# A change to a kernel

A Trainium2 kernel in Tile for eight cores. Each change is traced through the code before it is run; then its result is given, and at the end why.

## The inputs

From the reference program:

~~~python
D_MODEL = 2048
BATCH = 1
SEQ = 256
DEPTH = 1
CTX_LEN = 256
GRID_W = 64
D_CONV = D_MODEL // 2
CONV_WIDTH = 31
CONV_PAD = (CONV_WIDTH - 1) // 2
D_HGRN = D_MODEL // 2
HGRN_HEAD_DIM = 128
HGRN_HEADS = D_HGRN // HGRN_HEAD_DIM
HGRN_CHUNK = 64
D_FF = 4 * D_MODEL
N_MOD = 6
EPS = 1e-6
D_IN = 5 * D_HGRN + 2 * D_CONV + 2 * D_MODEL
kernel_name = 'hybrid_conformer_hgrn2_diffusion_block'
_drawn_inputs = setup_float32
def setup_float32(seed: int = 0) -> dict:
    key = jax.random.key(0)
    ks = jax.random.split(key, 24)
    f32 = jnp.float32
    def nrm(k, shape, scale):
        return jax.random.normal(k, shape, f32) * scale
    def gain(k, shape):
        return 1.0 + 0.05 * jax.random.normal(k, shape, f32)
    return {
        'x': nrm(ks[0], (BATCH, SEQ, D_MODEL), 1.0),
        'c': nrm(ks[1], (BATCH, D_MODEL), 1.0),
        'ctx': nrm(ks[2], (BATCH, CTX_LEN, D_MODEL), 1.0),
        'c_ctx': nrm(ks[3], (D_MODEL,), 1.0),
        'w_mod': nrm(ks[4], (DEPTH, D_MODEL, N_MOD * D_MODEL), 0.5 * D_MODEL ** -0.5),
        'b_mod': nrm(ks[5], (DEPTH, N_MOD * D_MODEL), 0.02),
        'norm_pre_mix': gain(ks[6], (DEPTH, D_MODEL)),
        'norm_post_mix': gain(ks[7], (DEPTH, D_MODEL)),
        'norm_pre_mlp': gain(ks[8], (DEPTH, D_MODEL)),
        'norm_post_mlp': gain(ks[9], (DEPTH, D_MODEL)),
        'w_in': nrm(ks[10], (DEPTH, D_MODEL, D_IN), D_MODEL ** -0.5),
        'conv_dw_w': nrm(ks[11], (DEPTH, CONV_WIDTH, D_CONV), CONV_WIDTH ** -0.5),
        'conv_dw_b': nrm(ks[12], (DEPTH, D_CONV), 0.02),
        'conv_ln_g': gain(ks[13], (DEPTH, D_CONV)),
        'conv_ln_b': nrm(ks[14], (DEPTH, D_CONV), 0.02),
        'conv_pw_w': nrm(ks[15], (DEPTH, D_CONV, D_MODEL), D_CONV ** -0.5),
        'hgrn_lb_logits': nrm(ks[16], (2, DEPTH + 1, D_HGRN), 0.5),
        'hgrn_norm_g': gain(ks[17], (DEPTH, D_HGRN)),
        'hgrn_out_w': nrm(ks[18], (DEPTH, D_HGRN, D_MODEL), D_HGRN ** -0.5),
        'w_out': nrm(ks[19], (DEPTH, D_MODEL, D_MODEL), D_MODEL ** -0.5),
        'mlp_w1': nrm(ks[20], (DEPTH, D_MODEL, D_FF), D_MODEL ** -0.5),
        'mlp_w2': nrm(ks[21], (DEPTH, D_FF, D_MODEL), D_FF ** -0.5),
    }
def setup_float32(seed=0):
    import zlib
    import numpy as np
    out = dict(_drawn_inputs(seed))
    spreads = {}
    factors = {'ctx': 5.557,
     'c_ctx': 6.981,
     'norm_pre_mix': 3.022,
     'norm_post_mix': 3.584,
     'norm_pre_mlp': 3.554,
     'norm_post_mlp': 3.82,
     'conv_dw_b': 20.792,
     'conv_ln_g': 23.655,
     'conv_ln_b': 61.48,
     'hgrn_lb_logits': 6.371,
     'hgrn_norm_g': 5.442}
    for name, (base, spread) in spreads.items():
        noise = np.random.default_rng([zlib.crc32(name.encode()), seed]).standard_normal(out[name].shape)
        drawn = base * np.exp(spread * noise) if base else spread * noise
        out[name] = __import__('jax').numpy.asarray(drawn.astype(out[name].dtype))
    for name, factor in factors.items():
        out[name] = (out[name] * factor).astype(out[name].dtype)
    return out
def setup_inputs():
    return {k: jnp.asarray(v).astype(jnp.bfloat16) for k, v in setup_float32(0).items()}
~~~

## The kernel

This version passes the check below. Parts that the changes do not touch are left out, as marked.

~~~python
import ml_dtypes
import numpy as np
from concourse import bass, mybir
BF = mybir.dt.bfloat16
F32 = mybir.dt.float32
U16 = mybir.dt.uint16
ALU = mybir.AluOpType
AF = mybir.ActivationFunctionType
ET = mybir.EngineType
GROUPS = [list(range(8))]
EPS = 1e-6
LEVELS = (1, 2, 4, 8, 16, 32, 64)
def input_shard_spec():
    return {}
def _constants():
    p = np.arange(128)
    ident = np.eye(128)
    stacked = (p[:, None] % 64 == np.arange(64)[None, :]).astype(float)
    masks = [ident]
    for b in LEVELS:
        masks.append(((p[:, None] // (2 * b) == p[None, :] // (2 * b)) & (p[:, None] // b != p[None, :] // b)).astype(float))
    sel = np.zeros((128, 2, 32))
    for h in range(2):
        sel[p, h, h * 16 + p % 16] = 1.0
    same = (p[:, None] % 16 == p[None, :] % 16).astype(float)
    cat = lambda parts: np.concatenate(parts, 1).astype(ml_dtypes.bfloat16)
    return cat([ident, stacked]), cat(masks), cat([sel.reshape(128, 64), same])
def kernel(tc, ins, outs):
    nc = tc.nc
    with tc.manual_schedule(engines={ET.PE, ET.Activation, ET.DVE, ET.SP}):
        _body(tc, nc, ins, outs[0])
def _body(tc, nc, ins, out):
    v, s, g, pe, sp = nc.vector, nc.scalar, nc.gpsimd, nc.tensor, nc.sync
    tabs = [nc.inline_tensor(t, name=f"tab{n}") for n, t in enumerate(_constants())]
    x, ctx = ins["x"], ins["ctx"]
    w_mod, w_in = ins["w_mod"], ins["w_in"]
    with (
        tc.sbuf_pool(name="w", bufs=1) as wp,
        tc.sbuf_pool(name="a", bufs=1) as ap,
        tc.psum_pool(name="ps", bufs=6) as pp,
    ):
        def ps(name, shape=(128, 512), dt=F32, tag="p"):
            return pp.tile(list(shape), dt, name=name, tag=tag, **({} if tag == "p" else {"bufs": 1}))
        KB = 1024
        place = {}
        def region(start, *names):
            at = start
            for nm, size in names:
                place[nm] = at
                at += size
        region(0, ("Tf", 2 * KB), ("Tr", 2 * KB), *[(f"T{z}{2 << n}", max(32, 1024 >> n)) for n in range(7) for z in "fr"],
               ("sg_ff0", KB), ("sg_fb0", KB), ("sg_ff1", KB), ("sg_fb1", KB),
               ("fc0", KB), ("fc1", KB), ("ec0", KB), ("ec1", KB), ("kc0", KB), ("kc1", KB),
               *[(f"XY{n}", KB) for n in range(10)])
        region(64 * KB, ("fa0", 4 * KB), ("fa1", 4 * KB))
        region(72 * KB, ("t1", 2 * KB), ("t2", 2 * KB))
        region(40 * KB, ("ym0", 4 * KB), ("ym1", 4 * KB))
        region(76 * KB, ("ys0", 4 * KB), ("ys1", 4 * KB), ("at0", 2 * KB), ("at1", 2 * KB))
        region(108 * KB, ("sqj", 4 * KB), ("sqd", 4 * KB))
        region(124 * KB, ("ht", 16 * KB))
        region(124 * KB, ("vec", 4 * KB), ("wide0", 3 * KB), ("x10", KB), ("x11", KB), ("h20", KB), ("h21", KB), ("yg0", KB),
               ("yg1", KB), ("wide3", KB), ("rl", 2 * KB))
        def sb(name, shape, dt=F32, **kw):
            if name in place:
                return wp.tile(list(shape), dt, name=name, offset=place[name])
            return ap.tile(list(shape), dt, name=name, **kw)
        def gather(dst, src, stream):
            with tc.collective(replica_groups=GROUPS, shared_outs=[dst[:]], sems=1, stream=stream) as cc:
                inc = cc.remote_dma_broadcast_einops(dst[:], src, remote_sem=cc.sems[0], repeat="R p f -> S p R f")
                cc.wait_inc(cc.sems[0], inc, acquire=[dst[:]])
        ra = sb("ra", [32, 128], BF)
        s.dma_start(out=ra[0:16, :], in_=ins["c"][0, :].rearrange("(a b) -> a b", b=128))
        s.dma_start(out=ra[16:32, :], in_=ins["c_ctx"][:].rearrange("(a b) -> a b", b=128))
        ct0 = sb("ct0", [128, 192], BF)
        s.dma_start(out=ct0[:], in_=tabs[0][:, :])
# ... lines 76 to 78 left out
        sel, same = ct[:, 0:64].rearrange("p (j t) -> p j t", j=2), ct[:, 64:192]
        xr = wp.tile([128, 4, 2048], BF, name="xr", offset=0)
        wm1 = wp.tile([128, 16, 512], BF, name="wm1", offset=16 * KB)
        wi = {}
        off = 32 * KB
        for nm, wdt in (("ff", 128), ("fb", 128), ("q", 128), ("i", 128), ("cg", 128), ("cv", 128), ("g", 128),
                        ("gc", 256), ("gh", 256)):
            wi[nm] = wp.tile([128, 16, wdt], BF, name="wi_" + nm, offset=off)
            off += 16 * wdt * 2
        wm2 = wp.tile([128, 16, 768], BF, name="wm2", offset=76 * KB)
        wm3 = wp.tile([128, 16, 256], BF, name="wm3", offset=100 * KB)
        wpw = wp.tile([128, 8, 256], BF, name="wpw", offset=108 * KB)
        wo = wp.tile([128, 8, 256], BF, name="wo", offset=112 * KB)
        wout = wp.tile([128, 2, 2048], BF, name="wout", offset=116 * KB)
        sync = mybir.DependencyInfo(mybir.DependencyClass.Sync, mybir.DependencyReason.DATA)
        chain = []
        def load(out_, in_, after=None, lag=None):
            d = sp.dma_start(out=out_, in_=in_).ins
            if after is not None:
                tc.add_manual_dep(d, after.name, sync)
            if lag is not None:
                tc.add_manual_dep(d, chain[-lag].name, sync)
            chain.append(d)
        def load_k(out_, in_, parts, between=0, **kw):
            step = out_.shape[1] // parts
            for n in range(parts):
                load(out_[:, n * step:(n + 1) * step, :], in_[:, n * step:(n + 1) * step, :], **kw)
                if between:
                    fill(between)
        for t in range(2):
            load(xr[:, t, :], x[0, t * 128:t * 128 + 128, :])
        pid = sp.partition_id()
        def wmod_cols(chunk):
            return w_mod[0, :, bass.ds(pid * 256 + chunk * 2048, 256)].rearrange("(k p) n -> p k n", p=128)
        offs = {"i": 0, "ff": 1024, "fb": 2048, "q": 3072, "g": 4096}
        def load_wi(nm, parts=2, **kw):
            t = wi[nm]
            if nm in offs:
                load_k(t, w_in[0, :, bass.ds(pid * 128 + offs[nm], 128)].rearrange("(k p) n -> p k n", p=128), parts, **kw)
            elif nm in ("cv", "cg"):
                base = 5120 if nm == "cv" else 6144
                for h in range(2):
                    load(t[:, :, h * 64:(h + 1) * 64],
                         w_in[0, :, bass.ds(pid * 64 + base + h * 512, 64)].rearrange("(k p) n -> p k n", p=128),
                         lag=kw["lag"])
            else:
                base = 7168 if nm == "gc" else 9216
                load_k(t, w_in[0, :, bass.ds(pid * 256 + base, 256)].rearrange("(k p) n -> p k n", p=128), parts, **kw)
# ... lines 127 to 129 left out
        def load_mod_rows(dst, h):
            sp.dma_start(out=dst, in_=rowed(ins["b_mod"][0, bass.ds(pid * 256 + h * 2048, 256)]))
        def load_gain_rows(dst, nm):
            sp.dma_start(out=dst, in_=rowed(ins[nm][0, bass.ds(pid * 256, 256)]))
# ... lines 134 to 136 left out
        for h in range(2):
            for kh in range(2):
                load(wm1[:, kh * 8:kh * 8 + 8, h * 256:(h + 1) * 256], wmod_cols(h)[:, kh * 8:kh * 8 + 8, :])
        rb = sb("rb", [28, 128], BF)
        v.memset(rb[:], 0.0)
        cw = ins["conv_dw_w"]
        hh, hv = bass.ds(pid * 64, 64), bass.ds(pid * 64 + 512, 64)
        small = [lambda: sp.dma_start(out=rb[23:27, :],
                                      in_=ins["hgrn_lb_logits"][:, :, bass.ds(pid * 128, 128)].rearrange("a b n -> (a b) n")),
                 lambda: sp.dma_start(out=rb[0:16, 0:64], in_=cw[0, 0:31:2, hh]),
                 lambda: sp.dma_start(out=rb[0:15, 64:128], in_=cw[0, 1:31:2, hh]),
                 lambda: sp.dma_start(out=rb[16:20, 64:128], in_=cw[0, 12:19:2, hv]),
                 lambda: sp.dma_start(out=rb[16:19, 0:64], in_=cw[0, 13:18:2, hv])]
        for n, nm in enumerate(("conv_dw_b", "conv_ln_g", "conv_ln_b")):
            small.append(lambda n=n, nm=nm: sp.dma_start(out=rb[20 + n:21 + n, 0:64], in_=ins[nm][0:1, hh]))
            small.append(lambda n=n, nm=nm: sp.dma_start(out=rb[20 + n:21 + n, 64:128], in_=ins[nm][0:1, hv]))
        small.append(lambda: sp.dma_start(out=rb[27:28, :], in_=ins["hgrn_norm_g"][0:1, bass.ds(pid * 128, 128)]))
        for h in range(4):
            small.append(lambda h=h: load_mod_rows(rbn[2 + 2 * h:4 + 2 * h, :], 2 + h))
        for n, nm in enumerate(("norm_post_mix", "norm_pre_mlp", "norm_post_mlp")):
            small.append(lambda n=n, nm=nm: load_gain_rows(rbn[10 + 2 * n:12 + 2 * n, :], nm))
        def fill(n):
            for _ in range(min(n, len(small))):
                small.pop(0)()
        gcw = w_in[0, :, bass.ds(pid * 256 + 7168, 256)].rearrange("(k p) n -> p k n", p=128)
        for n in range(4):
            load(wi["gc"][:, n * 4:n * 4 + 4, :], gcw[:, n * 4:n * 4 + 4, :], lag=4)
            fill(2)
        mhalf = sb("mhalf", [128, 2])
        v.memset(mhalf[:], -0.5)
        epst = sb("epst", [128, 1])
        v.memset(epst[:], EPS)
        g8 = sb("g8", [128, 4, 2])
        v.memset(g8[:], 1.0)
        warm = sb("warm", [128, 1])
        s.activation(warm[:], epst[:], AF.Sigmoid)
        rst = sb("rst", [128, 4])
        ssq = sb("ssq", [128, 2, 4])
        dg = sb("dg", [128, 4, 128], BF)
        junk = sb("junk", [128, 256], BF)
        sqj = sb("sqj", [128, 1024], BF)
        sqd = sb("sqd", [128, 1024], BF)
        def square_sum(t):
            v.scalar_tensor_tensor(sqd[:], xr[:, t, 0:1024], 1.0, xr[:, t, 0:1024], ALU.mult, ALU.mult,
                                   accum_out=ssq[:, 0, t:t + 1])
            s.activation(sqj[:], xr[:, t, 1024:2048], AF.Square, accum_out=ssq[:, 1, t:t + 1])
        def token_scale(w):
            sl = slice(2 * w, 2 * w + 2)
            v.tensor_tensor(rst[:, sl], ssq[:, 0, sl], ssq[:, 1, sl], ALU.add)
            v.tensor_scalar(rst[:, sl], rst[:, sl], 1.0 / 2048, EPS, ALU.mult, ALU.add)
            last = g.tensor_tensor(rst[:, sl], rst[:, sl], mhalf[:, 0:2], ALU.pow)
            for t in (2 * w, 2 * w + 1):
                v.tensor_scalar(dg[:, t, :], ident, rst[:, t:t + 1], None, ALU.mult)
            return last.ins
        square_sum(0)
        pc = ps("pc", (128, 32), BF)
        pe.transpose(pc[:], ra[:], ident[0:32, 0:32])
        sgc_ = sb("sgc_", [128, 32])
# ... lines 195 to 204 left out
        v.tensor_copy(cm1[:], prm[:])
        pm = ps("pm", (128, 2, 2, 2))
        def mod1(h):
            for b in range(2):
                for k in range(16):
                    pe.matmul(pm[:, h, b, :], lhsT=wm1[:, k, h * 256 + b * 128:h * 256 + b * 128 + 128], rhs=sct[:, k, :],
                              start=k == 0, stop=k == 15)
# ... lines 212 to 214 left out
        def transpose_pair(w, kp, tag="p"):
            px = ps("px", tag=tag)
            for kk in range(2):
                k = kp * 2 + kk
                for t in range(2):
                    pe.matmul(px[:, kk * 256 + t * 128:kk * 256 + (t + 1) * 128],
                              lhsT=xr[:, w * 2 + t, k * 128:(k + 1) * 128], rhs=dg[:, w * 2 + t, :], start=True, stop=True)
            return px
        xp = [transpose_pair(0, kp, "p" if kp < 5 else ("Zf", "Zr")[kp - 5]) for kp in range(4)]
        mod1(1)
        m1s = sb("m1s", [128, 2, 2, 2])
        v.tensor_tensor(m1s[:].rearrange("p h b w -> p (h b) w"), pm[:].rearrange("p h b w -> p (h b) w"),
                        cm1[:, 0:4].unsqueeze(2).to_broadcast([128, 4, 2]), ALU.add)
        v.scalar_tensor_tensor(m1s[:, 1], m1s[:, 1], 1.0, cm1[:, 4:6].unsqueeze(2).to_broadcast([128, 2, 2]),
                                          ALU.add, ALU.mult)
        mcol = sb("mcol", [128, 8, 8])
        xp += [transpose_pair(0, kp, "p" if kp < 5 else ("Zf", "Zr")[kp - 5]) for kp in range(4, 7)]
        gather(mcol, m1s[:].rearrange("p h b w -> p (h b w)"), "m1")
        mc = mcol[:].rearrange("p r (h b w) -> p r h b w", h=2, b=2)
        for t in (2, 3):
            load(xr[:, t, :], ctx[0, t % 2 * 128:t % 2 * 128 + 128, :], lag=3)
            fill(2)
        load_wi("q", lag=3, between=2)
        load_wi("ff", lag=3, between=2)
        load_wi("fb", lag=3, between=2)
        load(mk[:].rearrange("p a b -> p (a b)"), tabs[1][:, :])
        for nm in ("cg", "cv", "i", "g", "gh"):
            load_wi(nm, lag=3, between=2)
        for h in range(2):
            load(wpw[h * 64:(h + 1) * 64],
                 ins["conv_pw_w"][0, h * 512:(h + 1) * 512, bass.ds(pid * 256, 256)].rearrange("(k p) n -> p k n", p=64), lag=3)
        load(wo[:], ins["hgrn_out_w"][0, :, bass.ds(pid * 256, 256)].rearrange("(k p) n -> p k n", p=128), lag=3)
        for h in range(3):
            load_k(wm2[:, :, h * 256:(h + 1) * 256], wmod_cols(2 + h), 4, lag=4)
        load(ct[:], tabs[2][:, :])
        load_k(wout, ins["w_out"][0, bass.ds(pid * 256, 256), :].rearrange("(k p) n -> p k n", p=128), 2, lag=3)
        xo = sb("xo", [128, 2, 256], BF)
        for ch in range(8):
            sp.dma_start(out=xo[ch * 16:(ch + 1) * 16, :, :],
                         in_=x[0].rearrange("(j t) f -> t j f", j=2)[bass.ds(pid * 16, 16), :, ch * 256:(ch + 1) * 256])
        ht = sb("ht", [128, 16, 512], BF)
        def modulate_pair(px, w, kp):
            for kk in range(2):
                k = kp * 2 + kk
                sl = ht[:, k, w * 256:(w + 1) * 256]
                src_, sc_, sh_ = px[:, kk * 256:(kk + 1) * 256], mc[:, kp, 1, kk, w:w + 1], mc[:, kp, 0, kk, w:w + 1]
                if k % 2:
                    s.activation(sl, src_, AF.Identity, scale=sc_, bias=sh_)
                else:
                    v.tensor_scalar(sl, src_, sc_, sh_, ALU.mult, ALU.add)
        xp.append(transpose_pair(0, 7))
        for kp in range(8):
            modulate_pair(xp[kp], 0, kp)
# ... lines 268 to 272 left out
        with tc.issue_after(x_scaled):
# ... lines 274 to 276 left out
            g.memset(uv[:], 0.0)
        class Proj:
            def __init__(self, nm, w=0, blk=0):
                self.t, self.k, self.nm, self.w, self.blk = ps("p_" + nm), 0, nm, w, blk
            def go(self, n=16):
                for k in range(self.k, self.k + n):
                    rhs = ht[:, k, self.w * 256:(self.w + 1) * 256]
                    pe.matmul(self.t[:, 0:256], lhsT=wi[self.nm][:, k, self.blk * 128:(self.blk + 1) * 128], rhs=rhs,
                              start=k == 0, stop=k == 15)
                self.k += n
                return self.t[:, 0:256]
        gate = {nm: sb("gate_" + nm, [128, 2, 256], BF) for nm in ("gc", "gh")}
        def gates(nm, pieces):
            both = [Proj(nm, blk=b) for b in range(2)]
            for _ in range(pieces):
                for b in range(2):
                    both[b].go(16 // pieces)
            for b in range(2):
                s.activation(gate[nm][:, b, :], both[b].t[:, 0:256], AF.Sigmoid)
        gates("gc", 8)
        square_sum(2)
        square_sum(3)
        token_scale(1)
        for kp in range(8):
            modulate_pair(transpose_pair(1, kp), 1, kp)
        pr = ps("pr", (128, 28), BF)
        pe.transpose(pr[:], rb[:], ident[0:28, 0:28])
        cols = sb("cols", [128, 28])
        v.tensor_copy(cols[:], pr[:])
        lbd = sb("lbd", [128, 2])
        lb = sb("lb", [128, 2])
        olb = sb("olb", [128, 2])
        lv = cols[:, 23:27].rearrange("p (a b) -> p a b", b=2)
        v.tensor_tensor(lbd[:], lv[:, :, 0], lv[:, :, 1], ALU.subtract)
        s.activation(lb[:], lbd[:], AF.Sigmoid)
        v.tensor_scalar(olb[:], lb[:], -1.0, 1.0, ALU.mult, ALU.add)
        g.tensor_tensor(dgc[:], stacked.unsqueeze(1).to_broadcast([128, 20, 64]),
                        cols[:, 0:20].unsqueeze(2).to_broadcast([128, 20, 64]), ALU.mult)
        pq = Proj("q").go()
        sq = sb("sq", [128, 256])
        s.activation(sq[:], pq, AF.Sigmoid)
        q = sb("q", [128, 256])
        v.scalar_tensor_tensor(q[:], pq, 128.0 ** -0.5, sq[:], ALU.mult, ALU.mult)
        kst = sb("kst", [128, 2, 256], BF)
        def context_keys(d, pf):
            nm = ("ff", "fb")[d]
            sg = sb(f"sg_{nm}1", [128, 256])
            s.activation(sg[:], pf, AF.Sigmoid)
            fc = sb(f"fc{d}", [128, 256])
            ec = sb(f"ec{d}", [128, 256])
            kc = sb(f"kc{d}", [128, 256])
            src = sg[:][:, rev] if d == 0 else sg[:]
            g.tensor_scalar(fc[:], src, olb[:, d:d + 1], lb[:, d:d + 1], ALU.mult, ALU.add)
            g.tensor_scalar(kc[:], fc[:], -1.0, 1.0, ALU.mult, ALU.add)
            def finish():
                v.memset(ec[:, 0:1], 1.0)
                v.tensor_tensor_scan(ec[:, 1:256], fc[:, 0:255], zer[:, 0:255], 1.0, ALU.mult, ALU.add)
                o_ = kst[:, d, :][:, rev] if d == 0 else kst[:, d, :]
                v.scalar_tensor_tensor(o_, kc[:], 1.0, ec[:], ALU.mult, ALU.mult)
            return finish
# ... lines 337 to 361 left out
        XY = [sb(f"XY{n}", [128, 2, 256], BF) for n in range(10)]
        sto = sb("sto", [128, 2, 128], BF)
        def level(li):
            B = (LEVELS + (128,))[li]
            n = 256 // (2 * B)
            xy = XY[1 + li]
            zin = Zf[:].rearrange("p c (n h b) -> p (c n) h b", h=2, b=B)[:, :, 1, :]
            s.copy(xy[:].rearrange("p c (n h b) -> p (c n) h b", h=2, b=B)[:, :, 1, :], zin)
            tt = Ts[li][0][:].rearrange("p c (n h) -> p (c n) h", h=2)[:, :, 0:1].to_broadcast([128, 2 * n, B])
            v.tensor_tensor(zin, zin, tt, ALU.mult)
            for c in range(2):
                zin = Zr[:, c, :][:, rev].rearrange("p (n h b) -> p n h b", h=2, b=B)[:, :, 0, :]
                s.copy(xy[:, c, :].rearrange("p (n h b) -> p n h b", h=2, b=B)[:, :, 0, :], zin)
            zin = Zr[:].rearrange("p c (n h b) -> p (c n) h b", h=2, b=B)[:, :, 1, :]
            tt = Ts[li][1][:].rearrange("p c (n h) -> p (c n) h", h=2)[:, :, 0:1].to_broadcast([128, 2 * n, B])
            v.tensor_tensor(zin, zin, tt, ALU.mult)
        def scores(n):
            t = ps("sc", (128, 2, 128))
            for sj in range(2):
                tj = 1 - sj if n == 8 else sj
                pe.matmul(t[:, sj, :], lhsT=XY[n][:, 1, sj * 128:(sj + 1) * 128], rhs=XY[n][:, 0, tj * 128:(tj + 1) * 128],
                          start=True, stop=True)
            if n == 8:
                v.tensor_copy(sto[:], t[:])
            else:
                m = mk[:, n, :].bitcast(U16).unsqueeze(1).to_broadcast([128, 2, 128])
                v.copy_predicated(std[:], m, t[:])
        def conv_inputs(cvs, scg):
            for lo in range(2):
                g.tensor_tensor(uh[lo * 64:lo * 64 + 64, :, 15 - lo:79 - lo], cvs[0:64].rearrange("p (r c) -> p r c", c=64),
                                scg[0:64, :].rearrange("p (r c) -> p r c", c=64), ALU.mult)
            for lo in range(2):
                g.tensor_tensor(uv[64 - lo * 64:128 - lo * 64, 3 - lo:7 - lo, :],
                                cvs[64:128].rearrange("p (r c) -> p r c", c=64),
                                scg[64:128, :].rearrange("p (r c) -> p r c", c=64), ALU.mult)
        kk_ = sb("kk_", [128, 256])
        def diagonal():
            g.tensor_tensor(kk_[:], Tf[:, 0, :], Tf[:, 1, :], ALU.add)
            g.tensor_scalar(XY[0][:, 1, :], kk_[:], -1.0, 2.0, ALU.mult, ALU.add)
            g.tensor_copy(XY[0][:, 0, :], q[:])
        vt = sb("vt", [128, 4, 128], BF)
        class Values:
            def __init__(self, h):
                self.h, self.t = h, ps("pv", (128, 2, 128))
            def go(self, t):
                for k in range(16):
                    pe.matmul(self.t[:, t, :], lhsT=ht[:, k, (self.h * 2 + t) * 128:(self.h * 2 + t + 1) * 128],
                              rhs=wi["i"][:, k, :], start=k == 0, stop=k == 15)
            def out(self):
                s.copy(vt[:, self.h * 2:self.h * 2 + 2, :], self.t[:])
        level(0)
        pfbc = Proj("fb", w=1).go()
        pcg_ = Proj("cg")
        pcg_.go(8)
        scores(1)
        finish_b = context_keys(1, pfbc)
        level(1)
        pcg = pcg_.go(8)
        scores(2)
        level(2)
        scg = sb("scg", [128, 256])
        s.activation(scg[:], pcg, AF.Sigmoid)
        pcv_ = Proj("cv")
        pcv_.go(8)
        scores(3)
        level(3)
        pcv = pcv_.go(8)
        cvs = sb("cvs", [128, 256])
        s.copy(cvs[:], pcv)
        conv_inputs(cvs, scg)
        scores(4)
        level(4)
        va = Values(0)
        va.go(0)
        scores(5)
        level(5)
        va.go(1)
        va.out()
        scores(6)
        pch, pcw = ps("pch"), ps("pcw")
        for k in range(8):
            pe.matmul(pch[0:64, 0:256], lhsT=dgc[:, k, :], rhs=uh[:, :, 2 * k:2 * k + 64], start=k == 0, stop=False)
        level(6)
        scores(7)
        for k in range(8, 16):
            pe.matmul(pch[0:64, 0:256], lhsT=dgc[:, k, :], rhs=uh[:, :, 2 * k:2 * k + 64], start=False, stop=k == 15)
        for k in range(4):
            pe.matmul(pcw[64:128, 0:256], lhsT=dgc[:, 16 + k, :], rhs=uv[:, 2 * k:2 * k + 4, :], start=k == 0, stop=k == 3)
        us = sb("us", [128, 256], BF)
        level(7)
        s.activation(us[64:128], pcw[64:128, 0:256], AF.Identity, bias=cols[64:128, 20:21])
        v.tensor_scalar(us[0:64], pch[0:64, 0:256], cols[0:64, 20:21], None, ALU.add)
        s.copy(XY[9][:, 0, :], Zf[:, 0, :])
        s.copy(XY[9][:, 1, :], Zr[:, 0, :][:, rev])
        scores(8)
        vb = Values(1)
        vb.go(0)
        put = ps("put", (128, 2, 128), BF, tag="Zf")
        bst = sb("bst", [128, 2, 6])
        for tj in range(2):
            pe.transpose(put[:, tj, :], us[:, tj * 128:(tj + 1) * 128], ident)
            v.bn_stats(bst[:, tj, :], put[:, tj, :])
        bsa = sb("bsa", [128, 8, 12])
        gather(bsa, bst[:].rearrange("p a b -> p (a b)"), "u")
        finish_b()
        diagonal()
        vb.go(1)
        vb.out()
        scores(0)
        pk = ps("pk", (128, 2, 2, 128), BF)
        for d in range(2):
            for t in range(2):
                pe.transpose(pk[:, d, t, :], kst[:, d, t * 128:(t + 1) * 128], ident)
        kt_ = sb("kt_", [128, 2, 2, 128], BF)
        s.copy(kt_[:], pk[:])
        pg_ = Proj("g")
        pg_.go(4)
        pst = ps("pst", (128, 2, 128))
        for d in range(2):
            for t in range(2):
                pe.matmul(pst[:, d, :], lhsT=kt_[:, d, t, :], rhs=vt[:, 2 + t, :], start=t == 0, stop=t == 1)
        st0 = sb("st0", [128, 2, 128], BF)
        s.copy(st0[:], pst[:])
        pg_.go(4)
        po = ps("po", (128, 2, 128), tag="Zr")
        for tj in range(2):
            tsl = slice(tj * 128, tj * 128 + 128)
            pe.matmul(po[:, tj, :], lhsT=XY[9][:, 0, tsl], rhs=st0[:, 0, :], start=True, stop=False)
            pe.matmul(po[:, tj, :], lhsT=XY[9][:, 1, tsl], rhs=st0[:, 1, :], start=False, stop=False)
            pe.matmul(po[:, tj, :], lhsT=std[:, tj, :], rhs=vt[:, tj, :], start=False, stop=False)
            pe.matmul(po[:, tj, :], lhsT=sto[:, 1 - tj, :], rhs=vt[:, 1 - tj, :], start=False, stop=True)
        pg = pg_.go(8)
        oss = sb("oss", [128, 2])
        ors = sb("ors", [128, 2])
        on = sb("on", [128, 2, 128], BF)
        for tj in range(2):
            s.activation(junk[:, 0:128], po[:, tj, :], AF.Square, accum_out=oss[:, tj:tj + 1])
        mv = sb("mv", [128, 2, 2])
        lrs = sb("lrs", [128, 2])
        un = sb("un", [128, 2, 128], BF)
        bsc = sb("bsc", [128, 2, 8, 6])
        v.tensor_copy(bsc[:].rearrange("p t r f -> p r t f"), bsa[:].rearrange("p r (t f) -> p r t f", t=2))
        for tj in range(2):
            v.bn_aggr(mv[:, tj, :], bsc[:, tj].rearrange("p r f -> p (r f)"))
        v.tensor_scalar(lrs[:], mv[:, :, 1], EPS, None, ALU.add)
        g.tensor_tensor(lrs[:], lrs[:], mhalf[:, 0:2], ALU.pow)
        sgg = sb("sgg", [128, 256])
        s.activation(sgg[:], pg, AF.Sigmoid)
        gg = sb("gg", [128, 256])
        pun = ps("pun", (128, 256), BF)
        pot = ps("pot", (128, 256), BF)
        for tj in range(2):
            v.tensor_scalar(un[:, tj, :], put[:, tj, :], mv[:, tj, 0:1], lrs[:, tj:tj + 1], ALU.subtract, ALU.mult)
        v.tensor_scalar(ors[:], oss[:], 1.0 / 128, EPS, ALU.mult, ALU.add)
        g.tensor_tensor(ors[:], ors[:], mhalf[:, 0:2], ALU.pow)
        both = [Proj("gh", blk=b) for b in range(2)]
        both[0].go(4)
        for tj in range(2):
            pe.transpose(pun[:, tj * 128:(tj + 1) * 128], un[:, tj, :], ident)
        both[0].go(12)
        zsg = sb("zsg", [128, 256])
        zl = sb("zl", [128, 256])
        zs = sb("zs", [128, 256], BF)
        s.activation(zsg[:], pun[:], AF.Sigmoid, scale=cols[:, 21:22], bias=cols[:, 22:23])
        v.tensor_scalar(zl[:], pun[:], cols[:, 21:22], cols[:, 22:23], ALU.mult, ALU.add)
        v.scalar_tensor_tensor(zs[:], zl[:], 1.0, zsg[:], ALU.mult, ALU.mult)
        za = sb("za", [128, 8, 256], BF)
        gather(za, zs[:], "z")
        for tj in range(2):
            v.tensor_scalar(on[:, tj, :], po[:, tj, :], ors[:, tj:tj + 1], None, ALU.mult)
        for tj in range(2):
            pe.transpose(pot[:, tj * 128:(tj + 1) * 128], on[:, tj, :], ident)
        v.scalar_tensor_tensor(gg[:], pg, cols[:, 27:28], sgg[:], ALU.mult, ALU.mult)
        os_ = sb("os_", [128, 256], BF)
        v.tensor_tensor(os_[:], pot[:], gg[:], ALU.mult)
        oa = sb("oa", [128, 8, 256], BF)
        gather(oa, os_[:], "o")
        both[1].go(16)
        for b in range(2):
            s.activation(gate["gh"][:, b, :], both[b].t[:, 0:256], AF.Sigmoid)
        s.activation(warm[:], gate["gh"][:, 1, 255:256], AF.Sqrt)
        w1 = wp.tile([128, 16, 1024], BF, name="w1", offset=0)
        for fg in range(2):
            load_k(w1[:, :, fg * 512:(fg + 1) * 512],
                   ins["mlp_w1"][0, :, bass.ds(pid * 1024 + fg * 512, 512)].rearrange("(k p) n -> p k n", p=128), 8, lag=4)
        load_k(wm3, wmod_cols(5), 4, lag=4)
        prn = ps("prn", (128, 16), BF)
        pe.transpose(prn[:], rbn[:], ident[0:16, 0:16])
        cm = sb("cm", [128, 16])
        v.tensor_copy(cm[:], prn[:])
        v.tensor_copy(g8[:, 0, :], cm[:, 10:12])
        v.tensor_copy(g8[:, 2:4, :], cm[:, 12:16].rearrange("p (a b) -> p a b", b=2))
        m2c = sb("m2c", [128, 4, 2])
        vec = sb("vec", [128, 4, 256])
        def mod2_columns(w, c0, n):
            t = ps("pm2", (128, 2 * n))
            for f in range(2 * n):
                for k in range(16):
                    pe.matmul(t[:, f:f + 1], lhsT=w[:, k, f * 128:(f + 1) * 128], rhs=sct[:, k, 0:1], start=k == 0, stop=k == 15)
            mine = m2c[:, c0:c0 + n, :]
            v.tensor_tensor(mine.rearrange("p a b -> p (a b)"), t[:], cm[:, 2 + 2 * c0:2 + 2 * (c0 + n)], ALU.add)
            if c0 <= 2 < c0 + n:
                v.tensor_scalar(m2c[:, 2, :], m2c[:, 2, :], 1.0, None, ALU.add)
            v.tensor_tensor(mine, mine, g8[:, c0:c0 + n, :], ALU.mult)
            every = sb(f"m2a{c0}", [128, 8, 2 * n])
            gather(every, mine.rearrange("p a b -> p (a b)"), f"m2{c0}")
            return every
        def mod2_rows(every, c0, n):
            wide = sb(f"wide{c0}", [128, 2 * n, 8, 16])
            g.tensor_copy(wide[:], every[:].rearrange("p r a -> p a r").unsqueeze(3).to_broadcast([128, 2 * n, 8, 16]))
            for a in range(n):
                t = ps("pvec", (128, 256))
                for b in range(2):
                    pe.matmul(t[:, b * 128:(b + 1) * 128], lhsT=wide[:, 2 * a + b].rearrange("p r q -> p (r q)"), rhs=identf[:],
                              start=True, stop=True)
                s.copy(vec[:, c0 + a, :], t[:])
        m2a = mod2_columns(wm2, 0, 3)
        t1 = sb("t1", [128, 2, 2, 128])
        t2 = sb("t2", [128, 2, 2, 128])
        mt = sb("mt", [128, 2, 256], BF)
        samef = sb("samef", [128, 128])
        v.tensor_copy(samef[:], same)
        def outproj(w, src, nm, j, dst):
            js = slice(j * 128, j * 128 + 128)
            t = ps("yo", (128, 2, 128))
            for b in range(2):
                for r in range(8):
                    pe.matmul(t[:, b, :], lhsT=w[:, r, b * 128:(b + 1) * 128], rhs=src[:, r, js], start=r == 0, stop=r == 7)
            v.tensor_tensor(dst[:, j], t[:], gate[nm][:, :, js], ALU.mult)
        def merged(j):
            outproj(wo, oa, "gh", j, t2)
            v.scalar_tensor_tensor(mt[:, :, j * 128:j * 128 + 128], t2[:, j], 1.0, t1[:, j], ALU.mult, ALU.add)
        def block(lhs, w, kn, n, ys):
            t = ps("py")
            for k in range(kn):
                pe.matmul(t[:], lhsT=lhs(k), rhs=w[:, k, n * 512:(n + 1) * 512], start=k == 0, stop=k == kn - 1)
            if n % 2:
                s.copy(ys[:, n * 512:(n + 1) * 512], t[:])
            else:
                v.tensor_copy(ys[:, n * 512:(n + 1) * 512], t[:])
        def scatter(j, ys, name):
            yr = sb(f"yr{j}", [128, 2048], BF)
            with tc.collective(replica_groups=GROUPS, shared_outs=[yr[:]], sems=1, stream=f"{name}{j}") as cc:
                inc = cc.remote_dma_broadcast_einops(yr[:], ys[:], remote_sem=cc.sems[0],
                                                     rearrange="R (S q) f -> S (R q) f", sizes=dict(S=8, R=8))
                cc.wait_inc(cc.sems[0], inc, acquire=[yr[:]])
            return yr
        def reduce(yr):
            t = ps("pred", (128, 256))
            for c in range(4):
                for h in range(2):
                    pe.matmul(t[c * 32:(c + 1) * 32, :], lhsT=sel[:, h, :], rhs=yr[:, (2 * c + h) * 256:(2 * c + h + 1) * 256],
                              start=h == 0, stop=h == 1, tile_position=(0, c * 32))
            return t
        def row_rstd(ss, name):
            t = ps("pss", (128, 1))
            pe.matmul(t[:], lhsT=samef[:], rhs=ss[:], start=True, stop=True)
            r = sb("r" + name, [128, 1])
            s.activation(r[:], t[:], AF.Sqrt, scale=1.0 / 2048, bias=epst[:])
            v.reciprocal(r[:], r[:])
            return r
        def warm_pe(n, src):
            t = ps("pw")
            for k in range(n):
                pe.matmul(t[:], lhsT=ident, rhs=src, start=True, stop=True)
        class Mid:
            def __init__(self, j, yr):
                self.j, self.yr = j, yr
            def a(self):
                j = self.j
                t = reduce(self.yr)
                self.ss = sb(f"ssa{j}", [128, 1])
                s.activation(junk[:], t[:], AF.Square, accum_out=self.ss[:])
                self.yg = sb(f"yg{j}", [128, 256])
                v.tensor_tensor(self.yg[:], t[:], vec[:, 0, :], ALU.mult)
            def b(self):
                j = self.j
                r = row_rstd(self.ss, f"a{j}")
                self.x1 = sb(f"x1{j}", [128, 256])
                v.scalar_tensor_tensor(self.x1[:], self.yg[:], r[:], xo[:, j, :], ALU.mult, ALU.add)
                self.ss = sb(f"ssb{j}", [128, 1])
                s.activation(junk[:], self.x1[:], AF.Square, accum_out=self.ss[:])
                self.h2 = sb(f"h2{j}", [128, 256])
                v.scalar_tensor_tensor(self.h2[:], self.x1[:], 1.0, vec[:, 2, :], ALU.mult, ALU.mult)
            def c(self):
                j = self.j
                r = row_rstd(self.ss, f"b{j}")
                self.h2b = sb(f"h2b{j}", [128, 256], BF)
                v.scalar_tensor_tensor(self.h2b[:], self.h2[:], r[:], vec[:, 1, :], ALU.mult, ALU.add)
            def d(self):
                j = self.j
                ph = ps("ph", (128, 2, 128), BF)
                for b in range(2):
                    pe.transpose(ph[:, b, :], self.h2b[:, b * 128:(b + 1) * 128], ident)
                hs_ = sb(f"hs{j}", [128, 256], BF)
                if j:
                    s.copy(hs_[:], ph[:].rearrange("p a b -> p (a b)"))
                else:
                    v.tensor_copy(hs_[:], ph[:].rearrange("p a b -> p (a b)"))
                self.ha = sb(f"ha{j}", [128, 8, 256], BF)
                gather(self.ha, hs_[:], f"h{j}")
        ysend = [sb(f"ym{j}", [128, 2048], BF) for j in range(2)]
        yrecv = []
        for j in range(2):
            if j == 0:
                outproj(wpw, za, "gc", 0, t1)
            merged(j)
            if j == 0:
                outproj(wpw, za, "gc", 1, t1)
            for n in range(4):
                block(lambda k: mt[:, k, j * 128:(j + 1) * 128], wout, 2, n, ysend[j])
            yrecv.append(scatter(j, ysend[j], "y"))
            if j == 0:
                mod2_rows(m2a, 0, 3)
        m0, m1 = Mid(0, yrecv[0]), Mid(1, yrecv[1])
        m0.a()
        m0.b()
        m0.c()
        m0.d()
        m1.a()
        m1.b()
        m1.c()
        w2 = wp.tile([128, 8, 2048], BF, name="w2", offset=32 * KB)
        for n in range(4):
            load_k(w2[:, :, n * 512:(n + 1) * 512],
                   ins["mlp_w2"][0, bass.ds(pid * 1024, 1024), n * 512:(n + 1) * 512].rearrange("(k p) n -> p k n", p=128), 4,
                   lag=4)
        at = [sb(f"at{j}", [128, 8, 128], BF) for j in range(2)]
        def mlp1(m, fg):
            t = ps("pa", (128, 4, 128))
            hv_ = m.ha[:].rearrange("p s (b ch q) -> p b ch s q", b=2, ch=8)
            for f in range(4):
                for k in range(16):
                    pe.matmul(t[:, f, :], lhsT=w1[:, k, (fg * 4 + f) * 128:(fg * 4 + f + 1) * 128], rhs=hv_[:, k % 2, k // 2],
                              start=k == 0, stop=k == 15)
            rl = sb("rl", [128, 4, 128])
            s.activation(rl[:], t[:], AF.Relu)
            v.scalar_tensor_tensor(at[m.j][:, fg * 4:fg * 4 + 4, :], t[:], 0.0, rl[:], ALU.max, ALU.mult)
        m1.d()
        mlp1(m0, 0)
        mlp1(m0, 1)
        m3a = mod2_columns(wm3, 3, 1)
        mlp1(m1, 0)
        mod2_rows(m3a, 3, 1)
        mlp1(m1, 1)
        class Tail:
            def __init__(self, m, yr):
                self.m, self.yr = m, yr
            def a(self):
                j = self.m.j
                t = reduce(self.yr)
                self.ss = sb(f"ssc{j}", [128, 1])
                s.activation(junk[:], t[:], AF.Square, accum_out=self.ss[:])
                self.yg = sb(f"y2g{j}", [128, 256])
                v.tensor_tensor(self.yg[:], t[:], vec[:, 3, :], ALU.mult)
            def b(self):
                j = self.m.j
                r = row_rstd(self.ss, f"c{j}")
                x2 = sb(f"x2{j}", [128, 256], BF)
                v.scalar_tensor_tensor(x2[:], self.yg[:], r[:], self.m.x1[:], ALU.mult, ALU.add)
                self.fa = sb(f"fa{j}", [128, 8, 256], BF)
                with tc.collective(replica_groups=GROUPS, shared_outs=[self.fa[:]], sems=1, stream=f"f{j}") as cc:
                    inc = cc.remote_dma_broadcast_einops(self.fa[:], x2[:], remote_sem=cc.sems[0],
                                                         repeat="R (c q) f -> S (R q) c f", sizes=dict(c=8))
                    cc.wait_inc(cc.sems[0], inc, acquire=[self.fa[:]])
            def c(self):
                j = self.m.j
                sp.dma_start(out=out[0, j * 128:(j + 1) * 128, :], in_=self.fa[:].rearrange("p c f -> p (c f)"))
        y2 = [sb(f"ys{j}", [128, 2048], BF) for j in range(2)]
        for n in range(4):
            block(lambda k: at[0][:, k, :], w2, 8, n, y2[0])
        t0 = Tail(m0, scatter(0, y2[0], "z"))
        block(lambda k: at[1][:, k, :], w2, 8, 0, y2[1])
        block(lambda k: at[1][:, k, :], w2, 8, 1, y2[1])
        t0.a()
        block(lambda k: at[1][:, k, :], w2, 8, 2, y2[1])
# ... lines 738 to 745 left out
~~~

## The check

Each version is built for the chip and then run in the instruction-level simulator with its race detector on. The run must end, and the outputs must be finite and agree with the reference within bounds. A version can fail by a data race, a semaphore race, a deadlock, NaN or inf, wrong values, a read of memory that it has not written, or a refusal by the build. The simulator fills memory that was never written with NaN and refuses most reads of bytes that still belong to an earlier tile. Tile gives a tile its slot at its first write; tiles of one tag take their slots in the order in which the code first writes them, while other ready work may be reordered; a deadlock over slots is found when the kernel is built. The race detector takes semaphore waits and drains, with what follows from them, as order. Queue order serves between TensorE's matmuls and transposes, except in the row-tile case below; on another engine it does not order a compute instruction's write after an earlier compute instruction's read, whatever the distance. It also counts as data races, when nothing orders them, two engines on one PSUM bank and 32-partition quadrant, reads included; two matmuls from different row tiles of one tiling mode into one bank and quadrant; and two Pool instructions in which different Q7 cores both read or both write the same 16 partitions, the cores being counted from each operand's start partition. A wait on an engine's compute instruction covers its earlier compute instructions. Most reads of SBUF or PSUM bytes last written under another tensor's name are refused, padding included.

## Change 1, to the kernel above

~~~diff
--- before.py
+++ after.py
@@ -55,11 +55,12 @@
         region(64 * KB, ("fa0", 4 * KB), ("fa1", 4 * KB))
         region(72 * KB, ("t1", 2 * KB), ("t2", 2 * KB))
         region(40 * KB, ("ym0", 4 * KB), ("ym1", 4 * KB))
-        region(76 * KB, ("ys0", 4 * KB), ("ys1", 4 * KB), ("at0", 2 * KB), ("at1", 2 * KB))
+        region(76 * KB, ("ys0", 4 * KB), ("ys1", 4 * KB), ("at0", 2 * KB), ("at1", 2 * KB),
+               ("vec", 4 * KB), ("x10", KB), ("x11", KB), ("h20", KB), ("h21", KB), ("yg0", KB), ("yg1", KB), ("wide3", KB))
+        region(108 * KB, ("rl", 2 * KB))
+        region(48 * KB, ("wide0", 3 * KB))
         region(108 * KB, ("sqj", 4 * KB), ("sqd", 4 * KB))
         region(124 * KB, ("ht", 16 * KB))
-        region(124 * KB, ("vec", 4 * KB), ("wide0", 3 * KB), ("x10", KB), ("x11", KB), ("h20", KB), ("h21", KB), ("yg0", KB),
-               ("yg1", KB), ("wide3", KB), ("rl", 2 * KB))
         def sb(name, shape, dt=F32, **kw):
             if name in place:
                 return wp.tile(list(shape), dt, name=name, offset=place[name])
@@ -160,7 +161,7 @@
                 small.pop(0)()
         gcw = w_in[0, :, bass.ds(pid * 256 + 7168, 256)].rearrange("(k p) n -> p k n", p=128)
         for n in range(4):
-            load(wi["gc"][:, n * 4:n * 4 + 4, :], gcw[:, n * 4:n * 4 + 4, :], lag=4)
+            load(wi["gc"][:, n * 4:n * 4 + 4, :], gcw[:, n * 4:n * 4 + 4, :], lag=5)
             fill(2)
         mhalf = sb("mhalf", [128, 2])
         v.memset(mhalf[:], -0.5)
@@ -232,7 +233,7 @@
         gather(mcol, m1s[:].rearrange("p h b w -> p (h b w)"), "m1")
         mc = mcol[:].rearrange("p r (h b w) -> p r h b w", h=2, b=2)
         for t in (2, 3):
-            load(xr[:, t, :], ctx[0, t % 2 * 128:t % 2 * 128 + 128, :], lag=3)
+            load(xr[:, t, :], ctx[0, t % 2 * 128:t % 2 * 128 + 128, :], lag=5)
             fill(2)
         load_wi("q", lag=3, between=2)
         load_wi("ff", lag=3, between=2)
@@ -247,7 +248,6 @@
         for h in range(3):
             load_k(wm2[:, :, h * 256:(h + 1) * 256], wmod_cols(2 + h), 4, lag=4)
         load(ct[:], tabs[2][:, :])
-        load_k(wout, ins["w_out"][0, bass.ds(pid * 256, 256), :].rearrange("(k p) n -> p k n", p=128), 2, lag=3)
         xo = sb("xo", [128, 2, 256], BF)
         for ch in range(8):
             sp.dma_start(out=xo[ch * 16:(ch + 1) * 16, :, :],
@@ -293,10 +293,10 @@
                     both[b].go(16 // pieces)
             for b in range(2):
                 s.activation(gate[nm][:, b, :], both[b].t[:, 0:256], AF.Sigmoid)
-        gates("gc", 8)
         square_sum(2)
         square_sum(3)
         token_scale(1)
+        gates("gc", 8)
         for kp in range(8):
             modulate_pair(transpose_pair(1, kp), 1, kp)
         pr = ps("pr", (128, 28), BF)
@@ -410,11 +410,9 @@
             def out(self):
                 s.copy(vt[:, self.h * 2:self.h * 2 + 2, :], self.t[:])
         level(0)
-        pfbc = Proj("fb", w=1).go()
         pcg_ = Proj("cg")
         pcg_.go(8)
         scores(1)
-        finish_b = context_keys(1, pfbc)
         level(1)
         pcg = pcg_.go(8)
         scores(2)
@@ -431,12 +429,12 @@
         conv_inputs(cvs, scg)
         scores(4)
         level(4)
-        va = Values(0)
-        va.go(0)
+        pfbc_ = Proj("fb", w=1)
+        pfbc_.go(8)
         scores(5)
         level(5)
-        va.go(1)
-        va.out()
+        pfbc = pfbc_.go(8)
+        finish_b = context_keys(1, pfbc)
         scores(6)
         pch, pcw = ps("pch"), ps("pcw")
         for k in range(8):
@@ -454,17 +452,22 @@
         s.copy(XY[9][:, 0, :], Zf[:, 0, :])
         s.copy(XY[9][:, 1, :], Zr[:, 0, :][:, rev])
         scores(8)
-        vb = Values(1)
-        vb.go(0)
+        va = Values(0)
+        va.go(0)
         put = ps("put", (128, 2, 128), BF, tag="Zf")
         bst = sb("bst", [128, 2, 6])
         for tj in range(2):
             pe.transpose(put[:, tj, :], us[:, tj * 128:(tj + 1) * 128], ident)
+        for tj in range(2):
             v.bn_stats(bst[:, tj, :], put[:, tj, :])
         bsa = sb("bsa", [128, 8, 12])
         gather(bsa, bst[:].rearrange("p a b -> p (a b)"), "u")
         finish_b()
         diagonal()
+        va.go(1)
+        va.out()
+        vb = Values(1)
+        vb.go(0)
         vb.go(1)
         vb.out()
         scores(0)
@@ -490,12 +493,6 @@
             pe.matmul(po[:, tj, :], lhsT=XY[9][:, 1, tsl], rhs=st0[:, 1, :], start=False, stop=False)
             pe.matmul(po[:, tj, :], lhsT=std[:, tj, :], rhs=vt[:, tj, :], start=False, stop=False)
             pe.matmul(po[:, tj, :], lhsT=sto[:, 1 - tj, :], rhs=vt[:, 1 - tj, :], start=False, stop=True)
-        pg = pg_.go(8)
-        oss = sb("oss", [128, 2])
-        ors = sb("ors", [128, 2])
-        on = sb("on", [128, 2, 128], BF)
-        for tj in range(2):
-            s.activation(junk[:, 0:128], po[:, tj, :], AF.Square, accum_out=oss[:, tj:tj + 1])
         mv = sb("mv", [128, 2, 2])
         lrs = sb("lrs", [128, 2])
         un = sb("un", [128, 2, 128], BF)
@@ -505,41 +502,51 @@
             v.bn_aggr(mv[:, tj, :], bsc[:, tj].rearrange("p r f -> p (r f)"))
         v.tensor_scalar(lrs[:], mv[:, :, 1], EPS, None, ALU.add)
         g.tensor_tensor(lrs[:], lrs[:], mhalf[:, 0:2], ALU.pow)
-        sgg = sb("sgg", [128, 256])
-        s.activation(sgg[:], pg, AF.Sigmoid)
-        gg = sb("gg", [128, 256])
         pun = ps("pun", (128, 256), BF)
-        pot = ps("pot", (128, 256), BF)
         for tj in range(2):
             v.tensor_scalar(un[:, tj, :], put[:, tj, :], mv[:, tj, 0:1], lrs[:, tj:tj + 1], ALU.subtract, ALU.mult)
-        v.tensor_scalar(ors[:], oss[:], 1.0 / 128, EPS, ALU.mult, ALU.add)
-        g.tensor_tensor(ors[:], ors[:], mhalf[:, 0:2], ALU.pow)
-        both = [Proj("gh", blk=b) for b in range(2)]
-        both[0].go(4)
         for tj in range(2):
             pe.transpose(pun[:, tj * 128:(tj + 1) * 128], un[:, tj, :], ident)
-        both[0].go(12)
         zsg = sb("zsg", [128, 256])
         zl = sb("zl", [128, 256])
         zs = sb("zs", [128, 256], BF)
         s.activation(zsg[:], pun[:], AF.Sigmoid, scale=cols[:, 21:22], bias=cols[:, 22:23])
+        oss = sb("oss", [128, 2])
+        ors = sb("ors", [128, 2])
+        on = sb("on", [128, 2, 128], BF)
+        for tj in range(2):
+            s.activation(junk[:, 0:128], po[:, tj, :], AF.Square, accum_out=oss[:, tj:tj + 1])
         v.tensor_scalar(zl[:], pun[:], cols[:, 21:22], cols[:, 22:23], ALU.mult, ALU.add)
         v.scalar_tensor_tensor(zs[:], zl[:], 1.0, zsg[:], ALU.mult, ALU.mult)
         za = sb("za", [128, 8, 256], BF)
         gather(za, zs[:], "z")
+        v.tensor_scalar(ors[:], oss[:], 1.0 / 128, EPS, ALU.mult, ALU.add)
+        g.tensor_tensor(ors[:], ors[:], mhalf[:, 0:2], ALU.pow)
+        pg = pg_.go(8)
+        sgg = sb("sgg", [128, 256])
+        s.activation(sgg[:], pg, AF.Sigmoid)
+        gg = sb("gg", [128, 256])
+        v.scalar_tensor_tensor(gg[:], pg, cols[:, 27:28], sgg[:], ALU.mult, ALU.mult)
+        def gh_block(t, j, b):
+            for k in range(16):
+                pe.matmul(t[:, b, :], lhsT=wi["gh"][:, k, b * 128:(b + 1) * 128], rhs=ht[:, k, j * 128:(j + 1) * 128],
+                          start=k == 0, stop=k == 15)
+        def gh_out(t, j):
+            s.activation(gate["gh"][:, :, j * 128:(j + 1) * 128], t[:], AF.Sigmoid)
+        pgh = ps("pgh", (128, 2, 128))
+        gh_block(pgh, 0, 0)
+        pot = ps("pot", (128, 256), BF)
         for tj in range(2):
             v.tensor_scalar(on[:, tj, :], po[:, tj, :], ors[:, tj:tj + 1], None, ALU.mult)
         for tj in range(2):
             pe.transpose(pot[:, tj * 128:(tj + 1) * 128], on[:, tj, :], ident)
-        v.scalar_tensor_tensor(gg[:], pg, cols[:, 27:28], sgg[:], ALU.mult, ALU.mult)
         os_ = sb("os_", [128, 256], BF)
-        v.tensor_tensor(os_[:], pot[:], gg[:], ALU.mult)
+        o_sent = v.tensor_tensor(os_[:], pot[:], gg[:], ALU.mult).ins
         oa = sb("oa", [128, 8, 256], BF)
         gather(oa, os_[:], "o")
-        both[1].go(16)
-        for b in range(2):
-            s.activation(gate["gh"][:, b, :], both[b].t[:, 0:256], AF.Sigmoid)
-        s.activation(warm[:], gate["gh"][:, 1, 255:256], AF.Sqrt)
+        gh_block(pgh, 0, 1)
+        gh_out(pgh, 0)
+        load_k(wout, ins["w_out"][0, bass.ds(pid * 256, 256), :].rearrange("(k p) n -> p k n", p=128), 2, after=o_sent)
         w1 = wp.tile([128, 16, 1024], BF, name="w1", offset=0)
         for fg in range(2):
             load_k(w1[:, :, fg * 512:(fg + 1) * 512],
@@ -661,22 +668,25 @@
                 self.ha = sb(f"ha{j}", [128, 8, 256], BF)
                 gather(self.ha, hs_[:], f"h{j}")
         ysend = [sb(f"ym{j}", [128, 2048], BF) for j in range(2)]
-        yrecv = []
-        for j in range(2):
-            if j == 0:
-                outproj(wpw, za, "gc", 0, t1)
-            merged(j)
-            if j == 0:
-                outproj(wpw, za, "gc", 1, t1)
-            for n in range(4):
-                block(lambda k: mt[:, k, j * 128:(j + 1) * 128], wout, 2, n, ysend[j])
-            yrecv.append(scatter(j, ysend[j], "y"))
-            if j == 0:
-                mod2_rows(m2a, 0, 3)
-        m0, m1 = Mid(0, yrecv[0]), Mid(1, yrecv[1])
+        out_blocks = lambda j, ns: [block(lambda k: mt[:, k, j * 128:(j + 1) * 128], wout, 2, n, ysend[j]) for n in ns]
+        outproj(wpw, za, "gc", 0, t1)
+        merged(0)
+        outproj(wpw, za, "gc", 1, t1)
+        out_blocks(0, range(4))
+        m0 = Mid(0, scatter(0, ysend[0], "y"))
+        pgh = ps("pgh", (128, 2, 128))
+        for b in range(2):
+            gh_block(pgh, 1, b)
+        gh_out(pgh, 1)
+        s.activation(warm[:], gate["gh"][:, 1, 255:256], AF.Sqrt)
+        mod2_rows(m2a, 0, 3)
         m0.a()
+        merged(1)
         m0.b()
+        out_blocks(1, range(2))
         m0.c()
+        out_blocks(1, range(2, 4))
+        m1 = Mid(1, scatter(1, ysend[1], "y"))
         m0.d()
         m1.a()
         m1.b()
@@ -687,23 +697,24 @@
                    ins["mlp_w2"][0, bass.ds(pid * 1024, 1024), n * 512:(n + 1) * 512].rearrange("(k p) n -> p k n", p=128), 4,
                    lag=4)
         at = [sb(f"at{j}", [128, 8, 128], BF) for j in range(2)]
-        def mlp1(m, fg):
+        def mlp1(m, fg, between=None):
             t = ps("pa", (128, 4, 128))
             hv_ = m.ha[:].rearrange("p s (b ch q) -> p b ch s q", b=2, ch=8)
             for f in range(4):
                 for k in range(16):
                     pe.matmul(t[:, f, :], lhsT=w1[:, k, (fg * 4 + f) * 128:(fg * 4 + f + 1) * 128], rhs=hv_[:, k % 2, k // 2],
                               start=k == 0, stop=k == 15)
+                if f == 0 and between is not None:
+                    between()
             rl = sb("rl", [128, 4, 128])
             s.activation(rl[:], t[:], AF.Relu)
             v.scalar_tensor_tensor(at[m.j][:, fg * 4:fg * 4 + 4, :], t[:], 0.0, rl[:], ALU.max, ALU.mult)
-        m1.d()
-        mlp1(m0, 0)
+        mlp1(m0, 0, m1.d)
         mlp1(m0, 1)
         m3a = mod2_columns(wm3, 3, 1)
         mlp1(m1, 0)
+        mlp1(m1, 1)
         mod2_rows(m3a, 3, 1)
-        mlp1(m1, 1)
         class Tail:
             def __init__(self, m, yr):
                 self.m, self.yr = m, yr
~~~

### Trace

1. Hunks in the diff's order.
- Regions: `vec`, `x10`, `x11`, `h20`, `h21`, `yg0`, `yg1`, `wide3` move from 124 KB to follow `at1`; `rl` goes to 108 KB, `wide0` to 48 KB.
- The `gc` load goes from lag 4 to 5, the `xr` context loads from 3 to 5.
- The `wout` load moves from the early SP stream to after `o_sent`.
- `gates("gc", 8)` moves after `token_scale(1)`.
- `pfbc`/`context_keys(1)` move from level 0/1 to levels 4/5; `Values(0)` goes after `scores(8)`; the `bn_stats` get their own loop.
- The `pg`, `oss`, `ors` work moves later; the `gh` projection becomes `gh_block` per token half, tile `pgh` of tag p.
- The output stage is unrolled; `gh_block(pgh, 1, b)` runs after `out_blocks(0, ...)`, and `merged(1)` after `m0.a()`.
- `mlp1` takes `between`; `mod2_rows(m3a)` moves after `mlp1(m1, 1)`.

2. New addresses. `ys0` is 76–80 KB, `ys1` 80–84, `at0` 84–86, `at1` 86–88, `vec` 88–92, `x10` 92, `x11` 93, `h20` 94, `h21` 95, `yg0` 96, `yg1` 97, `wide3` 98–99. `wm2` is 16·768·2 = 24 KB at 76–100. Its last reads are the matmuls in `mod2_columns(wm2, 0, 3)`, ahead on PE of everything that feeds `vec`. `wm3` starts at 100. Closed by `m2a = mod2_columns(wm2, 0, 3)` preceding `mod2_rows`.

3. `rl` at 108–110 KB lies over `wpw` (108–112). The last `wpw` read is `outproj(wpw, za, "gc", 1, t1)`, before any `mlp1`. No trouble by address.

4. `wide0` at 48–51 KB (6·8·16·4 = 3072 B). The `wi` offsets from 32 KB in 4 KB steps are ff 32, fb 36, q 40, i 44, cg 48, cv 52, g 56; then gc 60–68 and gh 68–76 (16·256·2 = 8 KB each). `wide0` lies over `cg`, whose reads end at `pcg_.go(8)` in level 1. `w2` at 32–64 KB covers `wide0` afterwards, and is loaded after `mod2_rows(m2a, 0, 3)`. Closed.

5. Keeping `ht` alive. `gh_block(pgh, 1, b)` reads `ht[:, k, 128:256]` late. `ht` is 124–140 KB, and after hunk 1 no placed name is put over it. `wout` is 8 KB at 116–124 and stops where `ht` starts. That operand is intact.

6. The same late call also reads `wi["gh"]`, at 68–76 KB. Which names are placed there? `region(72 * KB, ("t1", 2 * KB), ("t2", 2 * KB))` puts `t1` at 72–74 and `t2` at 74–76, and `fa1` at 68–72. `t1` is 2·2·128·4 = 2048 B. So `t1` and `t2` cover the upper half of `wi["gh"]`: rows k = 8..15.
In the old code all `gh` matmuls ended with `both[1].go(16)`, before the first `outproj`. In the new code the first write of `t1` is the DVE multiply `v.tensor_tensor(dst[:, j], t[:], gate[nm][:, :, js], ALU.mult)` inside `outproj(wpw, za, "gc", 0, t1)`, and `gh_block(pgh, 1, 0)` with `lhsT=wi["gh"][:, k, ...]` comes later in the code.

7. Question: does the first write of `t1` wait for every accessor of `wi["gh"]`, or only for those already written? The kernel's printed lines answer it. `sqj` is at 108 KB and `wpw` at 108 KB; the `wpw` load stands in the code before `square_sum(2)`, which writes `sqj` over the same bytes, and `wpw` is read only much later. Were the load to wait only for earlier accesses, `square_sum(2)` would then overwrite the loaded weights. The version that passes therefore has the load held until all accessors of `sqj` are done, those later in the code included. A tile is given up once, after its last access.

8. Following the wait through the cycle:
- DVE: the write of `t1[:, 0]` needs `wi["gh"]` given up, so it waits for PE's `gh_block(pgh, 1, 1)`, k = 15.
- PE: the order is held by `manual_schedule(engines={ET.PE, ...})`. Before `gh_block(pgh, 1, 0)` stand the matmuls of `out_blocks(0, range(4))`, with `lhsT=mt[:, k, 0:128]`.
- `mt[:, :, 0:128]` is written by DVE in `merged(0)`: `v.scalar_tensor_tensor(mt[...], t2[:, j], 1.0, t1[:, j], ...)`. It reads `t1[:, 0]` and `t2[:, 0]`, and the write of `t2` also lies over `wi["gh"]`.
So DVE waits for PE's late `gh` matmuls, PE waits for `mt`, and `mt` waits for DVE's blocked write. DVE is among the engines of `manual_schedule` too, so nothing later on DVE can run past it.

9. Could the cycle be broken by PE running `gh_block(pgh, 1, ...)` early? The Trainium skill's TensorE page says that MATMULs start and complete in program order; only LDWEIGHTS is pulled ahead. PE is also among the manually ordered engines. Reordering gives no escape. If the slot wait were instead absent, `gh_block` would read rows 8..13 under `wi["gh"]` after `t1` and the first half of `t2` had been written there, a refused read; step 7 argues against that reading.

10. Remaining places, briefly. `wout` now loads with `after=o_sent` on SP; its DVE producer depends on nothing in `wout`, and `wout` is first read in `out_blocks(0)`. The lags 5 index `chain[-5]`: before the first `gc` load the printed loads are 2 `xr` and 4 `wm1`, so six entries exist. Fine.

11. `context_keys(1, pfbc)` still precedes `finish_b()` and `diagonal()`. `kst` is complete before the `pk` transposes, and `vt[:, 2 + t]` is written by `vb.out()` before `pst`. The order of `va` and `vb` is sound.

12. `gate["gh"][:, :, 0:128]` is written by `gh_out(pgh, 0)` before `merged(0)`, and the second half by `gh_out(pgh, 1)` before `merged(1)`. Each `gh_block` pair puts two sequential groups, in disjoint columns, into one bank. The first is complete before the second's `start`, so clearing the bits costs nothing. `gh_block(pgh, 0, 1)` starts after block b = 0 has stopped. Values would be right.

13. `m1.d` inside `mlp1(m0, 0)` allocates `ph` while `pa` is live: two p slots of six. `m1` exists by then. `mod2_rows(m3a)` still precedes the tails that read `vec[:, 3]`. No fault here.

14. Weighing: the only fault found is the overlap of `t1`/`t2` (72–76 KB) with `wi["gh"]` (68–76 KB), whose last read has moved behind the work that needs `t1`. The cycle of step 8 holds on every schedule. It is expected to surface as a deadlock over slots when the kernel is built; a refused read of overwritten weights is the lesser alternative.

Verdict before the run: it deadlocks (chance of passing: 4 in 100).

### Result

The version deadlocked.

~~~text
concourse.bass_interp.DeadlockException: Deadlock detected!
Tile yr0_1794 (needed by I-1796, InstRemoteDMABroadcastHostgenTriggerAnt from kernel.py::611) is waiting for a slot of tag 'yr0' (without tag= or offset=, a tile's tag is its name) of pool 'a' (bufs=1); all of that tag's slots are held by yr0_1234.
Tile t1_1156 (needed by I-1180, InstTensorTensor from kernel.py::597) is waiting for a slot of tag 'offset=73728 bytes=2048 bufs=1 align_bytes=32' of pool 'w' (bufs=1); live tiles on the bytes of that tag's free slots: wi_gh_122.
Tile yr1_1866 (needed by I-1868, InstRemoteDMABroadcastHostgenTriggerAnt from kernel.py::611) is waiting for a slot of tag 'yr1' (without tag= or offset=, a tile's tag is its name) of pool 'a' (bufs=1); all of that tag's slots are held by yr1_1355.
If the tiles on a line above must be live at the same time, raise bufs= for their tag or give some of them another tag.
If tiles on the same bytes must be live at the same time, give one of them other bytes, for example with offset= or a larger ring window.
Core 0, ins I-1198, InstTensorTensor from kernel.py::597 deadlocked waiting for instruction I-1180, InstTensorTensor from kernel.py::597 to start in instruction I-1198
Core 0, ins I-1199, InstTensorScalarPtr from kernel.py::600 deadlocked waiting for instruction I-1198, InstTensorTensor from kernel.py::597 to complete in instruction I-1199
Core 0, ins I-1199, InstTensorScalarPtr from kernel.py::600 deadlocked waiting for instruction I-1180, InstTensorTensor from kernel.py::597 to complete in instruction I-1199
Core 0, ins I-1217, InstTensorTensor from kernel.py::597 deadlocked waiting for instruction I-1199, InstTensorScalarPtr from kernel.py::600 to start in instruction I-1217
Core 0, ins I-1219, InstMatmult from kernel.py::604 deadlocked waiting for instruction I-1199, InstTensorScalarPtr from kernel.py::600 to complete in instruction I-1219
[cut]
~~~

## Trying a fix

Steps 6 and 8 found it: I-1180 is the first write of `t1_1156` at 73728 (72 KB), with `wi_gh_122` live there. `t1` and `t2` need bytes whose readers end early: 52 to 56 KB, where `wi["cv"]` is finished, keeps the late `gh_block(pgh, 1, b)`.

~~~diff
--- before.py
+++ after.py
@@ -54,5 +54,5 @@
                *[(f"XY{n}", KB) for n in range(10)])
         region(64 * KB, ("fa0", 4 * KB), ("fa1", 4 * KB))
-        region(72 * KB, ("t1", 2 * KB), ("t2", 2 * KB))
+        region(52 * KB, ("t1", 2 * KB), ("t2", 2 * KB))
         region(40 * KB, ("ym0", 4 * KB), ("ym1", 4 * KB))
         region(76 * KB, ("ys0", 4 * KB), ("ys1", 4 * KB), ("at0", 2 * KB), ("at1", 2 * KB),
~~~

`wi["cv"]` fills 52 to 56 KB and is last read by `pcv_.go(8)`, well before `outproj`. `wide0` ends at 51 KB. `w2` covers the new bytes, but its load stands after `merged(1)` and already waits for `ym1`, so no new cycle arises. `fa1` remains over `wi["gh"]` but is written only in the tail. The pool does not grow. The remaining risk is a second fault in the moved work, or in left-out lines, hidden so far. Chance of passing: 88 in 100.

The patched version passed the check.

The run confirms that moving `t1` and `t2` to 52–56 KB removes the deadlock, and no second fault appeared; the patched version was not run on a chip. It cures the fault and gives up no part of the change. The load of `w2` over the new bytes gains waits for `t1` and `t2`, but its wait for `ym1` already reaches past them. By the printed offsets, 56–60 KB, under `wi["g"]`, would also serve, though untried.

## Why change 1 failed

A tile's bytes go to another tile only after its last access, those later in the code included; that comes from the message, which names a live `wi_gh_122`, and from the offsets in the code. Before the change `both[1].go(16)` ended the `gh` reads ahead of the first `outproj`, so the same overlap was harmless.

On a chip. The build stops while the instructions are being ordered, so no program exists and nothing reaches a chip.

The trace in hindsight. Steps 6 to 8 decided it: the 72–76 KB overlap, the wait for the last access, and the DVE–PE cycle. The message bears out the overlap and the wait, and the patched version, which only moved the two tiles, passed.

Step 5 holds for the printed regions: `region(124 * KB, ("ht", 16 * KB))` places only `ht`. The count of six entries in step 10 is right for the printed lines, with left-out lines between them.

Step 7 inferred from `sqj` over `wpw` that later accesses hold a tile; the result settles that doubt, and with it the refused-read alternative of steps 9 and 14.

To carry over. When reads of a weight tile are moved later, list every tile placed on its bytes and first written after it, and check that the moved reads need not come after any of those first writes, whether through queue order or through data, on any engine.
